# A change to a kernel

A Trainium2 kernel in raw Bass. Each change is traced through the code before it is run; then its result is given, and at the end why.

## The inputs

From the reference program:

~~~python
D_MODEL = 2048
BATCH = 1
SEQ = 256
DEPTH = 1
HEAD_DIM = 128
MOBA_HEADS = 8
MOBA_BLOCK = 256
MOBA_TOPK = 3
DSA_HEADS = 8
IDX_HEADS = 16
IDX_DIM = 64
DSA_TOPK_MAX = 256
D_FF = 4 * D_MODEL
ROPE_THETA = 10000.0
Q_CHUNK = 32
RMS_EPS = 1e-6
MOBA_W = MOBA_HEADS * HEAD_DIM
DSA_W = DSA_HEADS * HEAD_DIM
IN_SIZES = (3 * MOBA_W, 3 * DSA_W, IDX_HEADS * IDX_DIM, IDX_DIM, IDX_HEADS, D_MODEL, D_MODEL)
D_IN = 3 * MOBA_W + 3 * DSA_W + IDX_HEADS * IDX_DIM + IDX_DIM + IDX_HEADS + 2 * D_MODEL
MIX_WIDTH = D_MODEL
DSWA_HEADS = (MIX_WIDTH // 2) // HEAD_DIM
DSWA_CONFIGS = ((128, 1), (512, 4), (2048, 16))
ROT_DIM = HEAD_DIM // 4
ROPE_THETA_2 = 500000.0
MLA_HEADS = (MIX_WIDTH // 2) // HEAD_DIM
Q_LORA_RANK = 512
KV_LORA_RANK = 512
QK_NOPE_DIM = 128
QK_ROPE_DIM = 64
V_HEAD_DIM = 128
D_FF_2 = 4 * D_MODEL
Q_BLOCK = 128
NORM_EPS = 1e-6
NEG_INF = -1e30
A_WIDTH = DSWA_HEADS * HEAD_DIM
IN_COLS = 3 * A_WIDTH + Q_LORA_RANK + KV_LORA_RANK + QK_ROPE_DIM
def setup_inputs(seed=0):
    out = dict(first_inputs(seed))
    for name, value in second_inputs(seed + 1).items():
        if name != "x":
            out[name + "_2"] = value
    return out
def setup_inputs(seed=0):
    import zlib
    import numpy as np
    out = dict(_drawn_inputs(seed))
    spreads = {}
    factors = {'g_pre_mix': 2.67,
     'g_post_mix': 4.01,
     'g_pre_ffn': 6.216,
     'g_post_ffn': 5.18,
     'q_latent_norm_2': 8.0,
     'kv_latent_norm_2': 2.726,
     'norm_attn_post_2': 4.732,
     'norm_mlp_pre_2': 4.114,
     'norm_mlp_post_2': 4.998}
    for name, (base, spread) in spreads.items():
        noise = np.random.default_rng([zlib.crc32(name.encode()), seed]).standard_normal(out[name].shape)
        drawn = base * np.exp(spread * noise) if base else spread * noise
        out[name] = __import__('jax').numpy.asarray(drawn.astype(out[name].dtype))
    for name, factor in factors.items():
        out[name] = (out[name] * factor).astype(out[name].dtype)
    return out
~~~

## The kernel

This version passes the check below. Parts that the changes do not touch are left out, as marked.

~~~python
from collections import deque
from contextlib import ExitStack
import numpy as np
import concourse.bass as bass
from concourse import mybir
ALU = mybir.AluOpType
ACT = mybir.ActivationFunctionType
F32 = mybir.dt.float32
F32R = mybir.dt.float32r
I32 = mybir.dt.int32
AX_X = mybir.AxisListType.X
D = 2048
# ... lines 13 to 20 left out
RAW = 3
RAW_EARLY = 4
RING = 4
# ... lines 24 to 30 left out
SLABS = {
    "qi": ("w_in", 6144, 1024, 0, 16), "kiwi": ("w_in", 7168, 80, 0, 16),
    "qB": ("w_in", 3072, 1024, 0, 16), "kB": ("w_in", 4096, 1024, 0, 16), "vB": ("w_in", 5120, 1024, 0, 16),
    "qA": ("w_in", 0, 1024, 0, 16), "kA": ("w_in", 1024, 1024, 0, 16), "vA": ("w_in", 2048, 1024, 0, 16),
    "ga0": ("w_in", 7248, 1024, 0, 16), "ga1": ("w_in", 8272, 1024, 0, 16),
    "gb0": ("w_in", 9296, 1024, 0, 16), "gb1": ("w_in", 10320, 1024, 0, 16),
    "ya0": ("w_moba_out", 0, 1024, 0, 8), "ya1": ("w_moba_out", 1024, 1024, 0, 8),
    "yb0": ("w_dsa_out", 0, 1024, 0, 8), "yb1": ("w_dsa_out", 1024, 1024, 0, 8),
    "wo0": ("w_o", 0, 1024, 0, 16), "wo1": ("w_o", 1024, 1024, 0, 16),
    "c2": ("w_in_2", 3072, 1024, 0, 16), "kr2": ("w_in_2", 4096, 64, 0, 16),
    "q2": ("w_in_2", 0, 1024, 0, 16), "k2": ("w_in_2", 1024, 1024, 0, 16), "v2": ("w_in_2", 2048, 1024, 0, 16),
    "uq0": ("w_uq_2", 0, 1024, 0, 4), "uq1": ("w_uq_2", 1024, 512, 0, 4),
    "ukv0": ("w_ukv_2", 0, 1024, 0, 4), "ukv1": ("w_ukv_2", 1024, 1024, 0, 4),
    "ob0": ("w_out_2", 0, 1024, 8, 16), "ob1": ("w_out_2", 1024, 1024, 8, 16),
# ... lines 45 to 51 stand in the diff
        SLABS[f"{_n}@{_q}"] = (*SLABS[_n][:3], PHASES[_q], PHASES[_q + 1])
SLABS["qi@0"], SLABS["qi@1"] = (*SLABS["qi"][:3], 0, 2), (*SLABS["qi"][:3], 2, PHASES[2])
for _b, _w1, _w2 in (("f", "w_ff1", "w_ff2"), ("g", "w_up_2", "w_down_2")):
    for _g in range(4):
        for _s in range(2):
            SLABS[f"{_b}u{_g}{_s}"] = (_w1, 2048 * _g + 1024 * _s, 1024, 0, 16)
            SLABS[f"{_b}d{_g}{_s}"] = (_w2, 1024 * _s, 1024, 16 * _g, 16 * _g + 16)
def tall(name):
    return name[0] in "fg" and name[1] == "u" and name[2:] != "00"
def slab_chunks(name):
    _, _, width, k0, k1 = SLABS[name]
# ... lines 63 to 65 left out
    pieces = [list(range(k, min(k + per, k1))) for k in range(k0, k1, per)]
    return [pieces[i:i + 2] for i in range(0, len(pieces), 2)]
def plan():
    out = []
    def mixed(slabs, other, every, skip=0, avoid=False):
        n = -skip
        for s in slabs:
            for i in range(len(slab_chunks(s))):
                out.append(("g", s, i))
# ... lines 75 to 77 left out
                if other and n > 0 and n % every == 0:
                    out.append(other.pop(0))
        assert not other
    def beside(chunks, other, counts):
        for c, n in zip(chunks, counts):
            out.append(c)
            for _ in range(n):
                out.append(other.pop(0))
# ... lines 86 to 93 left out
    mixed(["qi@2", "kiwi", "qB@2", "kB@2", "vB@2", "kA@2", "vA@2"], [], 1)
# ... lines 95 to 101 left out
def blocks_of(event):
# ... lines 103 to 105 left out
    if kind == "s":
        k0, k1 = PHASES[name:name + 2]
# ... lines 108 to 114 left out
def raw_slots(events):
    until = {5: events.index(("g", "kA@2", 0)), 3: events.index(("g", "qA", 0))}
    last, uses, out = {i: -1 for i in range(RAW + RAW_EARLY)}, [0] * (RAW + RAW_EARLY), []
    for n in range(len(events)):
        free = [i for i in last if i < RAW or n < until[5 if i >= 5 else 3]]
        i = min(free, key=last.get)
        uses[i] += 1
        out.append((i, uses[i], last[i]))
        last[i] = n
# ... lines 124 to 128 left out
    def tick(self, *keys):
        self.n += 1
        for k in keys:
            assert self.at.get(k, self.n) == self.n, k
            self.at[k] = self.n
        return self.sem, 1
# ... lines 135 to 144 left out
def work_of(items, engine):
    for item in items:
        if item[0] not in ("PE", "ACT", "DVE"):
            yield item
        elif item[0] == engine:
# ... lines 150 to 179 left out
        self.dma_start, self.memset = eng.dma_start, eng.memset
def segments(task):
    kind = task[0]
    if kind == "rope":
        return {"qi": 4, "q2": 2, "k2": 2, "uq": 2}.get(task[1], 4)
    if kind == "attention":
        return 13 if task[1] == "M" else 12
    return {"rot": 5, "turnx": 1, "ki": 2, "kr": 2, "index": 21, "mix": 4, "srow": 1, "gm": 4, "latents": 5,
            "rest": 5}[kind]
FIRST_EVAC = {"qA": ("index",), "gb0": ("attention", "B"), "v2": ("attention", "M")}
# ... lines 190 to 198 stand in the diff
        side.append([task, 0])
    def steps(k=1):
        while k > 0 and side:
            task, i = side[0]
            if i == segments(task):
# ... lines 204 to 218 stand in the diff
        if room is None:
            slot, before = at["ring"] % RING, slots[at["ring"] % RING]
            slots[slot] = len(pieces)
            at["ring"] += 1
        else:
            slot, before = room, at["done"]
        parts.setdefault(n, []).append(len(pieces))
# ... lines 226 to 236 stand in the diff
    def colsum(n):
        add("colsum", n)
        if events[n][0] == "s":
            for p, (k, _) in enumerate(X_TILES):
                if PHASES[events[n][1]] <= k < PHASES[events[n][1] + 1]:
                    later("turnx", p)
    def flush():
        for n in pending:
            colsum(n)
        pending.clear()
    def products():
        while held:
            add("product", held.popleft())
    def evac(name, t, b):
        if (t, b) == (0, 0) and name in FIRST_EVAC:
            finish(*FIRST_EVAC[name])
        add("evac", name, t, b)
        if name in PRODUCTS:
            held.append((name, t, b))
            if len(held) > 1 and (t, b) != (1, 1):
                add("product", held.popleft())
    def run(name, rate=1, head=None, tail=None, room=None, begin=0, end=None):
        i, total = begin, len(slab_chunks(name))
        width = SLABS[name][2]
        while i < (end or total):
            n = at["pos"]
            assert events[n] == ("g", name, i), (events[n], name, i)
# ... lines 264 to 273 left out
            while nx < len(events) and events[nx][0] != "g":
                if events[nx][2] == 0:
# ... lines 276 to 281 left out
            if hooks is not tail and hooks is not head:
                split(nx)
                if tail is not None and i == total - 4:
                    split(nx + 1, room)
# ... lines 286 to 288 left out
            due = list(pending)
            pending.clear()
            ps = [p for m in range(n, n + many) for p in parts[m]]
            while tiles:
                add("tilelow", *tiles.popleft())
            if width < 128:
                add("thin", name, ps)
                at["done"] = ps[-1]
            elif tall(name):
                add("tile", name, ps, i)
                at["done"] = ps[-1]
                add("tileout", name, i)
                tiles.append((name, i))
                steps(max(1, rate // 2))
            else:
                for t in range(2):
                    for b in range(nb):
                        cut, between = hooks.get((t, b, "within"), (0, None))
                        if cut:
                            add("bank", name, ps[:cut], t, b, i == 0, False)
                            between()
                        add("bank", name, ps[cut:], t, b, i == 0 and not cut, i + many == total)
                        if (t, b) == (1, nb - 1):
                            at["done"] = ps[-1]
# ... lines 313 to 320 left out
            pending.extend(sums)
# ... lines 322 to 330 left out
    def tail_hooks(c, name):
# ... lines 332 to 345 left out
        def norm():
            add("ACT", "evac", name, 1, 0)
            add("norm", c, 0)
            add("DVE", "evac", name, 1, 0)
        def within():
            if c == 0:
                split_piece(at["pos"] + 2, 0, only=("ACT",))
# ... lines 353 to 356 left out
            if c in LATE:
                for j in range(2):
                    split_piece(at["pos"] + 2, j, only=("ACT",))
        def out():
            add("DVE", "total", c, 1)
            add("DVE", "evac", name, 1, 1)
# ... lines 363 to 371 left out
    def after(c, name):
# ... lines 373 to 385 left out
        if c in LATE:
            lows = parts[n + 2]
            add("DVE", "split", lows[0])
            add("PE", "turn", c, 0, 4)
# ... lines 390 to 392 left out
            add("DVE", "low", c, 0, 4)
            add("DVE", "split", lows[1])
# ... lines 395 to 397 left out
        else:
            add("PE", "turn", c, 0, 4)
# ... lines 400 to 402 left out
            add("DVE", "split", parts[n + 2][0])
            add("DVE", "low", c, 0, 4)
            add("total2", c, 1)
            split_piece(n + 2, 1)
# ... lines 407 to 409 left out
        side.appendleft([("rest", c), 0])
        run(name, head=head)
        finish("rest", c)
    def ffn(f, c):
        for g in range(4):
            for s in range(2):
# ... lines 416 to 419 left out
                    add("row", f, 0)
                else:
                    run(f"{f}u{g}{s}")
                if not tall(f"{f}u{g}{s}"):
                    later("gm", f, g, s)
            for s in range(2):
                hooks = None
                if (g, s) == (3, 1):
                    drain()
                    hooks = tail_hooks(1 if f == "f" else 3, f"{f}d31")
                run(f"{f}d{g}{s}", tail=hooks, room=[("M", 0) if f == "f" else ("HT", 0, 0), ("HT", 0, 1)])
# ... lines 431 to 436 stand in the diff
        add("rowvec", n)
    add("xsquare", 0)
    add("xnorm", 0)
    for n in range(3):
        sums(n)
    for p in range(2):
        add("xq", p, 0)
    add("xsquare", 1)
    sums(3)
    add("xsquare", 2)
# ... lines 447 to 451 left out
    split_piece(4, 0, only=("ACT",))
    add("xhalves", 0)
    add("DVE", "split", parts[4][0])
    split_piece(4, 1)
    add("xq", 1, 1)
    add("bank", "qi@0", parts[4], 0, 0, True, True)
    evac("qi@0", 0, 0)
    sums(5, False)
    add("bank", "qi@0", parts[4], 0, 1, True, True)
    add("xturn", 1)
    evac("qi@0", 0, 1)
    sums(6)
    split(7)
    for b in range(2):
        add("bank", "qi@0", parts[4], 1, b, True, True)
        evac("qi@0", 1, b)
    at["done"] = parts[4][-1]
    add("bank", "qB@0", parts[7], 0, 0, True, False)
    for n in (8, 9):
        sums(n)
    add("rowcopy", 9)
    add("bank", "qB@0", parts[7], 0, 1, True, False)
    split_piece(10, 0)
    colsum(9)
    add("xhalves", 1)
    split_piece(10, 1)
    for b in range(2):
# ... lines 479 to 489 stand in the diff
            run("qi@1", end=1)
        flush()
        finish("turnx", X_TILES.index((PHASES[q + 1], 2)))
    run("qi@2")
    later("rope", "qi")
    run("kiwi")
    later("ki")
    later("index")
    for name in FIRST[1:]:
        run(f"{name}@2", 2)
    later("rope", "qB")
    later("rope", "kB")
    later("attention", "B")
    run("qA", 2)
    later("rope", "qA")
    later("rope", "kA")
    later("attention", "A")
# ... lines 507 to 509 left out
    finish("attention", "A")
# ... lines 511 to 513 left out
    later("mix", 0)
    run("ga1")
    finish("mix", 0)
    run("ya1")
    add("row", "mix", 1)
    later("mix", 1)
    later("srow", "mix")
    run("wo0")
    run("wo1", tail=tail_hooks(0, "wo1"), room=[("U", 0, 0), ("U", 0, 1)])
# ... lines 523 to 525 left out
    later("latents")
    run("kr2")
    run("q2")
    finish("latents")
    for name in ("uq0", "uq1", "ukv0", "ukv1"):
        run(name)
    later("rope", "uq")
    later("kr")
    later("attention", "M")
    run("k2")
    later("rope", "q2")
    later("rope", "k2")
    run("v2")
    later("attention", "D")
# ... lines 540 to 542 left out
    finish("attention", "D")
    for s in range(2):
        run(f"oa{s}", tail=tail_hooks(2, "oa1") if s else None, room=[("M", 0), ("HT", 0, 1)])
# ... lines 546 to 550 left out
    assert at["pos"] == len(events) and not side
    return events, items, pieces
LATE = (1, 2)
EARLY_ROOM = ([("M", 3), ("M", 5)], [("M", 1), ("M", 3)], [("M", 1), ("U", 1, 0)])
PRODUCTS = {"fd30": (1, 0), "fd31": (1, 1), "oa0": (2, 0), "oa1": (2, 1), "gd30": (3, 0), "gd31": (3, 1)}
def build(nc, stream, vecs, rows, consts, masks, x_in, pos_in, out):
    ctx = ExitStack()
    def sb(name, shape, dt=F32):
        return ctx.enter_context(nc.sbuf_tensor(name, shape, dt))
    def sem(name):
        return ctx.enter_context(nc.semaphore(f"s_{name}"))
    def signal(name):
        made.append(Signal(sem(name)))
        return made[-1]
    made = []
    raw = [sb(f"raw{i}", [128, 2048]) for i in range(RAW)]
# ... lines 567 to 574 stand in the diff
        MR = early.enter_context(nc.sbuf_tensor("MR", [128, 12 * 1024], F32R))
    M = sb("M", [128, 12 * 1024])
    VT = sb("VT", [128, V_N])
    CT = sb("CT", [128, C_N])
    CAUS = sb("CAUS", [128, 384])
    DB = sb("DB", [128, 384])
    QKT = sb("QKT", [128, 512])
    RT = sb("RT", [128, 512])
    TMP = sb("TMP", [128, 512])
    ACC = sb("ACC", [128, 1792])
    PB, PTB, FIRST_ROW = ACC[:, 1024:1408], ACC[:, 1408:1792], ACC[0:1, 512:1024]
    ONES = sb("ONES", [128, 128])
    KI = sb("KI", [128, 2, 128])
    WI = sb("WI", [128, 2, 16])
    AV = sb("AV", [128, 4, 16])
    SS = sb("SS", [128, 16])
    RS = sb("RS", [128, 8])
    ST = sb("ST", [128, 16])
    ROT = sb("ROT", [128, 288])
    POS = sb("POS", [128, 2], I32)
    TP = sb("TP", [128, 8])
    SUM = sb("SUM", [128, 8])
    RN = sb("RN", [128, 2])
    bank = [ctx.enter_context(nc.psum_tensor(f"ps{i}", [128, 512], F32)) for i in range(8)]
    landed = [sem(f"raw{i}_landed") for i in range(RAW + RAW_EARLY)]
# ... lines 600 to 607 left out
    silu_exp, xq, sine, tail_sq = signal("silu_exp"), signal("xq"), signal("sine"), signal("tail_sq")
    xnorm_v, affine_v = signal("xnorm_v"), signal("affine_v")
    lo, acc, summed, mods = signal("lo"), signal("acc"), signal("summed"), signal("mods")
# ... lines 611 to 616 left out
    events, items, pieces = work_order()
    last_piece = {p["n"]: i for i, p in enumerate(pieces)}
    place = raw_slots(events)
    in_u = {a: [max(n for n, q in enumerate(place) if q[0] == i) for i in slots] for a, slots in (("A", (3, 4)), ("B", (5, 6)))}
    offs, o = [], 0
    for ev in events:
        w = sum(b[3] for b in blocks_of(ev))
        offs.append((o, w))
        o += 128 * w
    def Mu(u, n, pat=None, **kw):
        v = M[:, u * 1024:(u + n) * 1024]
        return v.rearrange(pat, **kw) if pat else v
    def m2(u):
        return Mu(u, 2, "p (t n) -> p t n", t=2)
    def m4(u):
        return Mu(u, 4, "p (t n) -> p t n", t=2)
# ... lines 633 to 639 stand in the diff
        buf, k = {"HT": HT, "U": U}[slot[0]], 8 * slot[1] + 4 * slot[2]
        v = buf[:, k:k + 4, :, :].rearrange("p k h n -> p (k h n)")
        return v[:, 0:w], v[:, 1024:1024 + w]
    PLACE = {"qi": (0, 1024), "qB": (8, 1024), "kB": (10, 1024), "vB": (6, 1024), "kA": (2, 1024), "vA": (4, 1024),
             "qA": (0, 1024), "c2": (4, 1024), "q2": (0, 1024), "k2": (2, 1024), "v2": (4, 1024),
             "uq0": (4, 1536), "uq1": (5, 1536), "ukv0": (8, 2048), "ukv1": (9, 2048)}
    def stage(name):
        base, _, q = name.partition("@")
        if base in PLACE:
            return "first" if q == "0" else "more" if q else "m"
        if name in PRODUCTS:
# ... lines 651 to 654 left out
    def m_dst(name, t, b, width):
        u, row = PLACE[name.partition("@")[0]]
        c = u * 1024 + row * t + 512 * b
        return M[:, c:c + width]
# ... lines 659 to 672 left out
    def lhs(name, k, t):
# ... lines 674 to 681 left out
        if p in ("oa", "ob"):
            return U[:, k], ("o", "D", k) if k < 8 else ("o", "M", k - 8)
# ... lines 684 to 689 left out
    U0 = {"B": 8, "A": 0, "M": 8, "D": 0}
    def uq(t):
        return M[:, 4096 + 1536 * t:4096 + 1536 * t + 1536].rearrange("p (h d) -> p h d", h=8)
    def ukv(t):
        return M[:, 8192 + 2048 * t:8192 + 2048 * t + 2048].rearrange("p (h d) -> p h d", h=8)
    def att_in(A, what, h, t):
        if A == "M":
            return (uq(t)[:, h, 0:128], ukv(t)[:, h, 0:128], ukv(t)[:, h, 128:256])["qkv".index(what)]
        return m2(ATT[A]["qkv".index(what)])[:, t, 128 * h:128 * h + 128]
    def att_bias(A):
        return CAUS if A in "AM" else DB
    def att_ready(A):
        if A == "B":
            return [(roped, ("qB", 3)), (roped, ("kB", 3)), *in_m("vB@2")]
        if A == "A":
            return [(roped, ("qA", 3)), (roped, ("kA", 3)), *in_m("vA@2")]
        if A == "M":
# ... lines 707 to 727 left out
    def tile_place(name, i):
        k = 8 * int(name[3]) + i
        return ("u", name[0], int(name[2]), k), M[:, 2048 + 256 * (i % 4):2304 + 256 * (i % 4)], U[:, k]
    def turn_place(task, seg):
        kind = task[0]
        if kind == "turnx":
# ... lines 734 to 746 left out
    def turn_keys(task, seg):
        kind, k = task[0], turn_place(task, seg)[2]
        if kind == "turnx":
# ... lines 750 to 757 left out
    def arrived(n):
        i, turn, _ = place[n]
        return landed[i], 16 * turn
    def read_last(n):
        return lo(last_piece[n]) if events[n][0] == "g" else acc((n, 1))
    def by_rows(n):
        return events[n][0] == "a" and events[n][1] // D in (2, 5)
    def acc_width(n):
        kind, q, _ = events[n]
        return {"p": 256, "a": 1024}.get(kind) or 256 * (PHASES[q + 1] - PHASES[q])
    def mods_key(n):
        kind, c, _ = events[n]
        if kind == "p":
            return "av", 1, 2 * c
        return ("av", 1, PHASES[c]) if kind == "s" else ("av", c // D - 1, c % D // 128)
    def both_by_pe(n):
        return events[n] == ("p", 1, 0)
# ... lines 775 to 779 left out
    def sync(e):
        e.dma_start(VT[:, :], vecs).then_inc(vec_in, 16)
        e.dma_start(X[:, 0, :], x_in[0, 0:128, :]).then_inc(x_landed[0], 16)
        for n, (off, w) in enumerate(offs):
# ... lines 784 to 786 left out
            i, _, m = place[n]
            if m >= 0:
                if events[m][0] == "p":
# ... lines 790 to 793 left out
            e.dma_start(raw[i][:, 0:w], src).then_inc(landed[i], 16)
# ... lines 795 to 801 left out
    def gpsimd(e):
# ... lines 803 to 821 left out
        e.wait_ge(*halves(("o", "M", 7)))
# ... lines 823 to 825 left out
    def tensor(e):
        free = {b: () for b in range(8)}
        def bank_mm(name, ps, t, b, first, last):
# ... lines 829 to 834 left out
            for p in ps:
                H, L = piece_memory(p)
                ks = pieces[p]["ks"]
                for j, k in enumerate(ks):
# ... lines 839 to 841 left out
                    end = last and k == k1 - 1
# ... lines 843 to 845 left out
                    e.matmul(o, ah, H[:, c:c + bw], start=k == k0, stop=False)
                    e.matmul(o, al, H[:, c:c + bw], start=False, stop=False)
                    e.wait_ge(*lo(p))
                    ins = e.matmul(o, ah, L[:, c:c + bw], start=False, stop=end)
                    if done or end:
                        ins.then_inc(*gemm.tick(*([("piece", p)] if done else []), *([(name, t, b)] if end else [])))
            if last:
                free[2 * t + b] = [evacuated(name, t, b)]
        def thin(name, ps):
# ... lines 855 to 858 left out
            for p in ps:
                H, L = piece_memory(p)
                ks = pieces[p]["ks"]
                for j, k in enumerate(ks):
# ... lines 863 to 867 left out
                    e.matmul(o, H[:, c], a[:, 0, :], start=k == 0, stop=False)
                    e.matmul(o, H[:, c], a[:, 1, :], start=False, stop=False)
                    e.wait_ge(*lo(p))
                    ins = e.matmul(o, L[:, c], a[:, 0, :], start=False, stop=k == 15)
                ins.then_inc(*gemm.tick(("piece", p), *([(name, 0, 0)] if p == ps[-1] else [])))
            free[0] = [(evac_a, (name, 0, 0))]
        def tile(name, ps, i):
# ... lines 875 to 877 left out
            for p in ps:
                H, L = piece_memory(p)
                for j, k in enumerate(pieces[p]["ks"]):
# ... lines 881 to 885 left out
                    e.matmul(o[:, :], H[:, c], a.rearrange("p h n -> p (h n)"), start=k == 0, stop=False)
                    e.wait_ge(*lo(p))
                    ins = e.matmul(o[:, 0:256], L[:, c], a[:, 0, :], start=False, stop=k == 15)
                ins.then_inc(*gemm.tick(("piece", p), *([(name, i)] if p == ps[-1] else [])))
            free[i % 4] = [(evac_v, (name, i))]
        def row_vec(n):
            i = events[n][2]
# ... lines 893 to 897 left out
            for t in range(4):
                k = 4 * i + t
                w = 512 if both_by_pe(n) else 256
                ins = e.matmul(bank[4][0:1, 0:w], VT[:, V_C + k:V_C + k + 1], raw[place[n][0]][:, 512 * t:512 * t + w],
# ... lines 902 to 904 left out
        def column_sums(n):
            e.wait_ge(ones_set, 1)
            if events[n][0] == "p":
# ... lines 908 to 912 left out
                part = events[n][1] == 1
# ... lines 914 to 953 left out
        def x_turn(p):
# ... lines 955 to 964 left out
            ins.then_inc(*turned.tick(("turnx", p)))
            if p < 2:
                free[5] = free[6] = [(halves, ("h", 0, k + nk - 1, 1))]
            else:
                free[b] = [(scaled, ("turnx", p, 0))]
# ... lines 970 to 1020 left out
        def index(task, seg):
            if seg == 1:
                for s, k in free[7]:
                    e.wait_ge(*s(k))
                e.wait_ge(*roped(("ki", 2)))
                for t in range(2):
                    ins = e.transpose(bank[7][:, 128 * t:128 * t + 128], KI[:, t, :], idn)
                ins.then_inc(*turned.tick("ik"))
                free[7] = [(copied, "ik")]
            step = seg - 2
            g = step - 1
            if seg >= 2 and 0 <= g < 8:
                for i in range(2):
                    r, B = slice(64 * i, 64 * i + 64), bank[5 + i]
                    for s, k in free[5 + i]:
                        e.wait_ge(*s(k))
                    e.wait_ge(*copied("ik"))
                    e.wait_ge(*copied(("iq", g)))
                    e.matmul(B[:, 0:128], QKT[r, 0:128], QKT[r, 256:384], start=True, stop=True)
                    e.matmul(B[:, 128:384], QKT[r, 128:256], QKT[r, 256:512], start=True,
                             stop=True).then_inc(*score.tick(("i", g, i)))
                    free[5 + i] = [(copied, ("relu", g, i))]
            if seg >= 2 and 0 <= step < 8:
                for s, k in free[4]:
                    e.wait_ge(*s(k))
                e.wait_ge(*roped(("qi", 3)))
                for t in range(2):
                    ins = e.transpose(bank[4][:, 128 * t:128 * t + 128], m2(0)[:, t, 128 * step:128 * step + 128], idn)
                ins.then_inc(*turned.tick(("iq", step)))
                free[4] = [(copied, ("iq", step))]
        def attention(task, seg):
            A = task[1]
            rope_key = A == "M"
# ... lines 1054 to 1067 left out
            if 0 <= h < 8:
# ... lines 1069 to 1076 left out
                free7.append((halves, ("o", A, h)))
# ... lines 1078 to 1103 left out
            if 0 <= h < 8:
# ... lines 1105 to 1114 left out
                if rope_key:
# ... lines 1116 to 1120 left out
                    free7.append((copied, ("qr", A, h)))
            if free7:
                free[7] = free7
        tasks = {"turnx": turn_x, "gm": turn_u, "mix": turn_mix, "latents": turn_latents, "rest": turn_rest, "ki": ki,
                 "kr": kr, "index": index, "attention": attention}
        for kind, *what in work_of(items, "PE"):
# ... lines 1127 to 1144 left out
    def scalar(e):
        tmp = [None]
        ztile = [None] * 4
        def split(p):
            n, before = pieces[p]["n"], pieces[p]["before"]
            H, _ = piece_memory(p)
            c, w = pieces[p]["c"], pieces[p]["w"]
# ... lines 1152 to 1154 left out
            e.activation(H, raw[place[n][0]][:, c:c + w], ACT.Copy).then_inc(*hi.tick(p))
# ... lines 1156 to 1167 left out
        def float_out(task, seg, scale, shift):
# ... lines 1169 to 1172 left out
            nk = X_TILES[task[1]][1] if task[0] == "turnx" else 2
# ... lines 1174 to 1188 left out
        def row_copy(n):
            w = 512 if events[n][1] else 256
# ... lines 1191 to 1194 left out
        def x_halves(p):
            key, b, k, d = turn_place(("turnx", p), 0)
# ... lines 1197 to 1204 left out
        def turn_x(task, seg):
            k = X_TILES[task[1]][0]
            e.wait_ge(*turned(("turnx", task[1] - 2)))
            for t in range(2):
                x_quarter(task[1], t)
            e.wait_ge(*mods(("av", 1, max(q for q in PHASES if q <= k))))
# ... lines 1211 to 1276 left out
                if t:
                    e.wait_ge(*tail_sq((c, 0, 3)))
                e.activation(Mu(0, 2), X[:, t, :], ACT.Square,
                             accum_out=SS[:, 8 + 4 * t:9 + 4 * t]).then_inc(*tail_sq.tick((c, t, 3)))
            e.wait_ge(*stat(("n", c)))
            e.activation(RN[:, :], RN[:, :], ACT.Sqrt).then_inc(*root.tick(("n", c)))
        def norm(c, t):
            e.wait_ge(*stat(("n", c, t)))
            e.activation(RS[:, t:t + 1], RS[:, t:t + 1], ACT.Sqrt).then_inc(*root.tick(("n", c, t)))
        def total(c, t):
            e.wait_ge(*stat(("tot", c, t)))
# ... lines 1288 to 1296 stand in the diff
            e.wait_ge(*turned(("thin", "kiwi")))
            for t in range(2):
                p = bank[7][:, 128 * t:128 * t + 80]
                e.activation(KI[:, t, 0:64], p[:, 0:64], ACT.Copy).then_inc(*copied.tick(("ki", t)))
                ins = e.activation(WI[:, t, :], p[:, 64:80], ACT.Copy, scale=IDX_SCALE)
                ins.then_inc(*copied.tick(("thin", "kiwi") if t else ("wi", t)))
        def kr(task, seg):
            if seg == 0:
                e.wait_ge(*turned(("thin", "kr2")))
                e.wait_ge(*stat(("rn", 1)))
                for t in range(2):
                    e.activation(KI[:, t, 0:64], bank[7][:, 128 * t:128 * t + 64], ACT.Identity,
                                 scale=RN[:, t:t + 1]).then_inc(*copied.tick(("thin", "kr2") if t else ("kr2", 0)))
        def index(task, seg):
            if seg == 1:
                e.wait_ge(*turned("ik"))
                e.activation(QKT[:, 256:512], bank[7][:, 0:256], ACT.Copy).then_inc(*copied.tick("ik"))
            if seg < 2:
                return
            g = seg - 3
            if 0 <= g < 8:
                for i, R in enumerate((PB, PTB)):
                    e.wait_ge(*score(("i", g, i)))
                    if g:
                        e.wait_ge(*weighed((g - 1, i, 1)))
                    elif i == 0:
                        e.wait_ge(*turned(("thin", "kiwi")))
                    e.activation(R[:, :], bank[5 + i][:, 0:384], ACT.Relu).then_inc(*copied.tick(("relu", g, i)))
            g = seg - 2
            if 0 <= g < 8:
                e.wait_ge(*turned(("iq", g)))
                if g:
                    e.wait_ge(*score(("i", g - 1, 1)))
                e.activation(QKT[:, 0:256], bank[4][:, 0:256], ACT.Copy).then_inc(*copied.tick(("iq", g)))
        def attention(task, seg):
            A = task[1]
            rope_key = A == "M"
            step = seg - 2 if rope_key else seg - 1
            before = {"B": None, "A": "B", "M": "A", "D": "M"}[A]
# ... lines 1336 to 1362 left out
            if 0 <= h < 8:
                for t, (a, b) in enumerate(HALF):
                    e.wait_ge(*maxed((A, h, t)))
                    e.activation(PB[:, a:b], PB[:, a:b], ACT.Exp, bias=ST[:, t:t + 1], scale=-1.0,
                                 accum_out=ST[:, 2 + t:3 + t]).then_inc(*expd.tick((A, h, t)))
# ... lines 1368 to 1384 left out
        def evac(name, t, b):
# ... lines 1386 to 1388 left out
            if kind == "out":
                if name == "wo1" and (t, b) == (0, 0):
                    e.wait_ge(ones_set, 1)
                    e.activation(ST[:, 8:9], ONES[:, 0:1], ACT.Sqrt)
# ... lines 1393 to 1396 left out
            if kind == "add_out":
                c, s = PRODUCTS[name]
                if s == 1 and (t, b) == (0, 0):
                    e.wait_ge(ones_set, 1)
                    e.activation(ST[:, 8:9], ONES[:, 0:1], ACT.Sqrt)
# ... lines 1402 to 1413 left out
            elif kind == "up":
                dst = m2(2 * int(name[3]))[:, t, 512 * b:512 * b + 512]
# ... lines 1416 to 1419 left out
                e.activation(dst, p, ACT.Relu, **kw).then_inc(*evac_a.tick((name, t, b)))
# ... lines 1421 to 1429 left out
        def thin(name, ps):
# ... lines 1431 to 1447 left out
        tasks = {"turnx": turn_x, "gm": turn_const, "mix": turn_const, "latents": turn_latents, "rest": turn_rest,
                 "ki": ki, "kr": kr, "index": index, "attention": attention, "rot": rotary, "rope": mark_tmp}
# ... lines 1450 to 1482 left out
                update(*what)
            elif kind == "norm":
                norm(*what)
            elif kind == "seg" and what[0][0] in tasks:
                tasks[what[0][0]](*what)
                if what[0][0] == "kr":
                    mark_tmp(*what)
                elif what[0] == ("ki",) and what[1] == 1:
                    tmp[0] = roped, ("ki", 1)
    def vector(e):
# ... lines 1493 to 1503 stand in the diff
            ks = {"p": range(4 * i, 4 * i + 4), "s": (i,), "a": (2 * i, 2 * i + 1)}[kind]
            a = ACC[:, 0:w]
            for t, k in enumerate(ks):
                cs = VT[:, V_C + k:V_C + k + 1]
                r = raw[place[n][0]][:, w * t:w * t + w]
                if kind == "p":
                    r = raw[place[n][0]][:, 512 * t + 256:512 * t + 512]
                e.wait_ge(*arrived(n))
                key = (n, 1) if k == ks[-1] else (n, 0, k)
                if k == 0 or (kind == "p" and both_by_pe(n - 1) and t == 0):
                    e.wait_ge(*silu("c"))
# ... lines 1515 to 1520 left out
        def take_shift(slot, vcol, c, nc_, p):
            a = AV[:, slot, c:c + nc_]
            e.wait_ge(vec_in, 16)
            e.tensor_tensor(a, p, VT[:, vcol + c:vcol + c + nc_], ALU.add).then_inc(*mods.tick(("av", slot, c)))
        def take_scale(slot, vcol, gcol, c, nc_, p):
            a = AV[:, slot, c:c + nc_]
            e.wait_ge(vec_in, 16)
            e.tensor_tensor(a, p, VT[:, vcol + c:vcol + c + nc_], ALU.add).then_inc(*mods.tick(("plain", slot, c)))
            e.wait_ge(*mods(("plain", slot, c)))
            e.scalar_tensor_tensor(a, a, 1.0, VT[:, gcol + c:gcol + c + nc_], ALU.add,
                                   ALU.mult).then_inc(*mods.tick(("av", slot, c)))
        def column_sums(n):
            kind, col, _ = events[n]
            part, half = col // D, col % D // 1024
            freed[0] = n
            if by_rows(n):
                g = Mu(4, 2)
                e.wait_ge(row_in[R_GT1 if part == 2 else R_GT2], 16)
                for i in range(2):
                    dst = g[:, 1024 * half + 512 * i:1024 * half + 512 * i + 512]
                    e.wait_ge(*colsum((n, i)))
                    e.tensor_tensor(dst, bank[4 + i][:, :], dst, ALU.add).then_inc(*summed.tick((n, i)))
                return
            e.wait_ge(*colsum((n, 1)))
            if kind != "a":
                k0, nt = (2 * col, 2) if kind == "p" else (PHASES[col], PHASES[col + 1] - PHASES[col])
# ... lines 1547 to 1563 left out
        def low_out(task, seg):
            key, _, _, d = turn_place(task, seg)
            nk = X_TILES[task[1]][1] if task[0] == "turnx" else 2
            f = TMP[:, 0:256 * nk].rearrange("p (k n) -> p k n", k=nk)
            e.wait_ge(*high(key))
            e.tensor_tensor(d[:, :, 1, :], f, d[:, :, 0, :].bitcast(F32),
                            ALU.subtract).then_inc(*halves.tick(*turn_keys(task, seg)))
            tmp[0] = halves, turn_keys(task, seg)[-1]
        def x_halves(p):
            key, _, k, d = turn_place(("turnx", p), 0)
# ... lines 1574 to 1581 left out
            for i in range(2):
                e.wait_ge(*affine_v((p, 0)))
                e.wait_ge(*high((key, i)))
                e.tensor_tensor(d[:, i, 1, :], TMP[:, 256 * i:256 * i + 256], d[:, i, 0, :].bitcast(F32),
                                ALU.subtract).then_inc(*halves.tick(*turn_keys(key, 0)[2 * i:2 * i + 2]))
            tmp[0] = halves, turn_keys(key, 0)[-1]
        def turn_const(task, seg):
            key, b, _, d = turn_place(task, seg)
            e.wait_ge(*high(key))
            e.scalar_tensor_tensor(d[:, :, 1, :], bank[b][:, :].rearrange("p (k n) -> p k n", k=2),
                                   1.0 if task[0] == "gm" else 0.5, d[:, :, 0, :].bitcast(F32), ALU.mult,
                                   ALU.subtract).then_inc(*halves.tick(*turn_keys(task, seg)))
# ... lines 1594 to 1637 left out
        def rope(task, seg):
# ... lines 1639 to 1644 left out
            if name in ("uq", "q2", "k2"):
                e.wait_ge(*angle("rot"))
            if name == "qi":
                rope_part(name, heads(0, 16), 16, 32, icos, isin, seg)
            elif name == "uq":
                rope_part(name, lambda t: uq(t)[:, :, 128:192], 8, 32, lambda t: ROT[:, 48 * t + 16:48 * t + 48],
                          lambda t: ROT[:, 96 + 96 * t + 32:96 + 96 * t + 96], seg)
            elif name in ("q2", "k2"):
                rope_part(name, lambda t: heads(PLACE[name][0])(t)[:, :, 0:32], 8, 16, lambda t: ROT[:, 48 * t:48 * t + 16],
                          lambda t: ROT[:, 96 + 96 * t:96 + 96 * t + 32], seg)
            else:
                rope_part(name, heads(PLACE[name][0]), 8, 64, cos1, sin1, seg)
        def ki(task, seg):
            if seg == 0:
                return
            e.wait_ge(*copied(("thin", "kiwi")))
            for t in range(2):
                rope_part("ki", lambda t: KI[:, t, 0:64].unsqueeze(1), 1, 32, icos, isin, t)
            e.wait_ge(*roped(("ki", 1)))
            e.tensor_copy(KI[:, :, 64:128], KI[:, :, 0:64]).then_inc(*roped.tick(("ki", 2)))
        def kr(task, seg):
            e.wait_ge(*copied(("thin", "kr2")))
            e.wait_ge(*angle("rot"))
# ... lines 1668 to 1674 stand in the diff
                e.tensor_copy(PF, POS[:, :]).then_inc(*angle.tick("pf"))
                e.wait_ge(*angle("pf"))
                for t in range(2):
                    e.tensor_scalar(A[:, 48 * t:48 * t + 48], CT[:, C_FREQ:C_FREQ + 48], PF[:, t:t + 1], None,
                                    ALU.mult).then_inc(*angle.tick(("a", t)))
                e.wait_ge(*angle(("a", 1)))
            turn_by = 0.0 if seg < 2 else 0.25
            if seg in (0, 2):
                if seg == 2:
                    e.wait_ge(*sine(1))
                e.tensor_scalar(K, A, 1.0 / (2.0 * np.pi), turn_by, ALU.mult, ALU.add).then_inc(*angle.tick((seg, 0)))
                e.wait_ge(*angle((seg, 0)))
                e.tensor_scalar(K, K, MAGIC, None, ALU.add).then_inc(*angle.tick((seg, 1)))
                e.wait_ge(*angle((seg, 1)))
                e.tensor_scalar(K, K, -MAGIC, None, ALU.add).then_inc(*angle.tick((seg, 2)))
                src = A
                for i, part in enumerate(TWO_PI_PARTS):
                    e.wait_ge(*angle((seg, 2 + i)))
                    e.scalar_tensor_tensor(R2, K, -part, src, ALU.mult, ALU.add).then_inc(*angle.tick((seg, 3 + i)))
                    src = R2
            elif seg in (1, 3):
                e.wait_ge(*angle((seg - 1, 5)))
                e.tensor_scalar(R2, R2, turn_by * 2.0 * np.pi, None, ALU.add).then_inc(*angle.tick((seg, "shift")))
                e.wait_ge(*angle((seg, "shift")))
                e.tensor_scalar(R2, R2, 3.1415925, -3.1415925, ALU.min, ALU.max).then_inc(*angle.tick((seg, "clip")))
            else:
                rt = ROT[:, 96:288].rearrange("p (t n) -> p t n", t=2)
                si = SI.rearrange("p (t n) -> p t n", t=2)
                e.wait_ge(*sine(3))
                for a, n, c in ((0, 16, 0), (16, 32, 32)):
                    e.tensor_scalar(rt[:, :, c:c + n], si[:, :, a:a + n], -1.0, None,
                                    ALU.mult).then_inc(*angle.tick(("minus", a)))
                    e.tensor_copy(rt[:, :, c + n:c + 2 * n], si[:, :, a:a + n]).then_inc(
                        *angle.tick("rot" if a else ("plus", a)))
        def index(task, seg):
            S = RT[:, 0:384]
            if seg == 2:
                e.wait_ge(caus_in, 16)
                e.tensor_scalar(S, CAUS[:, :], 1.0, None, ALU.mult).then_inc(*weighed.tick("start"))
            g = seg - 3
            if 0 <= g < 8:
                for i, R in enumerate((PB, PTB)):
                    e.wait_ge(*copied(("relu", g, i)))
                    for t, (a, b) in enumerate(HALF):
                        w = WI[:, t, 2 * g + i:2 * g + i + 1]
                        e.wait_ge(weighed.sem, weighed.n)
                        e.scalar_tensor_tensor(S[:, a:b], R[:, a:b], w, S[:, a:b], ALU.mult,
                                               ALU.add).then_inc(*weighed.tick((g, i, t)))
            r = seg - 12
            if 0 <= r < 8:
                e.wait_ge(weighed.sem, weighed.n)
                for t, (a, b) in enumerate(HALF):
                    if r or t:
                        e.wait_ge(picked.sem, picked.n)
                    e.max(TP[:, :], S[:, a:b]).then_inc(*picked.tick((r, t, "top")))
                    e.wait_ge(*picked((r, t, "top")))
                    e.match_replace(S[:, a:b], TP[:, :], S[:, a:b], SENT).then_inc(*picked.tick((r, t)))
            if seg == 20:
                e.wait_ge(*picked((7, 1)))
                e.tensor_scalar(S, S, SENT, -NEG, ALU.is_equal, ALU.mult).then_inc(*picked.tick("is"))
                e.wait_ge(*picked("is"))
                e.tensor_tensor(S, S, CAUS[:, :], ALU.add).then_inc(*picked.tick("in"))
                e.wait_ge(*picked("in"))
                e.tensor_scalar(DB[:, :], S, NEG, None, ALU.add).then_inc(*picked.tick("db"))
        def attention(task, seg):
            A = task[1]
            step = seg - 2 if A == "M" else seg - 1
            scale = MLA_SCALE if A == "M" else SCALE
            if seg == 0 or (A == "M" and seg == 1):
                return
            h = step - 3
            if 0 <= h < 8:
                u = U0[A] + h
                e.wait_ge(*high(("o", A, h)))
                e.tensor_tensor(U[:, u, 1, :], bank[7][:, 0:256], U[:, u, 0, :].bitcast(F32),
                                ALU.subtract).then_inc(*halves.tick(("o", A, h)))
            h = step - 1
            if 0 <= h < 8:
# ... lines 1753 to 1760 left out
                elif A != "B":
                    e.wait_ge(*turned({"A": ("p", "B", 7), "M": ("thin", "kr2"), "D": ("p", "M", 7)}[A]))
                e.wait_ge(*score(("s", A, h)))
                for t, (a, b) in enumerate(HALF):
                    e.tensor_tensor_reduce(PB[:, a:b], bank[5][:, a:b], att_bias(A)[:, a:b], -scale, 3e38, ALU.add, ALU.min,
                                           ST[:, t:t + 1]).then_inc(*maxed.tick((A, h, t)))
                e.wait_ge(*expd((A, h, 1)))
                e.reciprocal(ST[:, 4:6], ST[:, 2:4]).then_inc(*recip.tick((A, h)))
                e.wait_ge(*recip((A, h)))
                for t, (a, b) in enumerate(HALF):
                    e.tensor_scalar(PB[:, a:b], PB[:, a:b], ST[:, 4 + t:5 + t], None,
# ... lines 1772 to 1777 left out
        def weigh(name, s, t, b, dst, src):
# ... lines 1779 to 1785 left out
            e.tensor_tensor(dst, src, g, ALU.mult).then_inc(*product.tick((name, t, b)))
# ... lines 1787 to 1790 left out
        def evac(name, t, b):
# ... lines 1792 to 1798 left out
            if kind == "up":
                dst = m2(2 * int(name[3]))[:, t, 512 * b:512 * b + 512]
                e.wait_ge(*evac_a((name, t, b)))
                e.tensor_tensor(dst, dst, dst, ALU.mult).then_inc(*evac_v.tick((name, t, b)))
# ... lines 1803 to 1806 left out
            if kind == "more":
                dst = m_dst(name, t, b, 512)
                s, k = evacuated(f"{base}@{int(q) - 1}", t, b)
                e.wait_ge(*s(k))
                e.tensor_tensor(dst, p, dst, ALU.add).then_inc(*evac_v.tick((name, t, b)))
# ... lines 1812 to 1816 left out
            elif kind == "branch":
                s = int(name[2])
                dst = y_dst(s, t, b)
                g = m2(6)[:, t, 512 * b:512 * b + 512]
                e.wait_ge(*evac_a(("g" + name[1:], t, b)))
                if name[1] == "b":
                    e.scalar_tensor_tensor(dst, g, 1.0, p, ALU.add, ALU.mult).then_inc(*evac_v.tick((name, t, b)))
# ... lines 1824 to 1827 left out
                e.tensor_tensor(dst, dst, TMP[:, :], ALU.add).then_inc(*mixed.tick((s, t, b)))
                tmp[0] = mixed, (s, t, b)
            else:
                s = int(name[-1])
                dst = y_dst(s, t, b)
# ... lines 1833 to 1836 left out
                else:
                    e.tensor_copy(dst, p).then_inc(*evac_v.tick((name, t, b)))
# ... lines 1839 to 1841 left out
                e.tensor_tensor(dst, p, dst, ALU.add).then_inc(*evac_v.tick((name, t, b)))
# ... lines 1843 to 1853 left out
        def tile_low(name, i):
            key, z, d = tile_place(name, i)
            e.wait_ge(*high(key))
            e.tensor_tensor(d[:, 1, :], z, d[:, 0, :].bitcast(F32), ALU.subtract).then_inc(*halves.tick(key))
# ... lines 1858 to 1892 left out
        def low(c, t, k0):
# ... lines 1894 to 1896 left out
            e.tensor_tensor(HT[:, k, 1, d], f, HT[:, k, 0, d].bitcast(F32),
                            ALU.subtract).then_inc(*halves.tick(*[("h", c + 1, k0 + j, t) for j in range(2)]))
            if (t, k0) == (0, 2):
                tmp[0] = halves, ("h", c + 1, 2, 0)
        row_sums = {"mix": max(n for n, ev in enumerate(events) if ev[0] == "a" and ev[1] // D == 2),
                    "f": max(n for n, ev in enumerate(events) if ev[0] == "a" and ev[1] // D == 5)}
# ... lines 1903 to 1913 left out
        tasks = {"turnx": low_out, "gm": turn_const, "mix": turn_const, "latents": turn_latents, "rest": turn_rest,
                 "ki": ki, "kr": kr, "index": index, "attention": attention, "rot": rotary, "rope": rope,
                 "srow": scale_row}
        for kind, *what in work_of(items, "DVE"):
# ... lines 1918 to 1965 left out
def kernel(**inputs):
# ... lines 1967 to 1978 left out
    for ev in plan():
        parts.append(np.concatenate([a[w][0, 128 * k:128 * k + 128, c0:c0 + width]
# ... lines 1981 to 1993 left out
~~~

## The check

Each version is built for the chip and then run in the instruction-level simulator with its race detector on. The run must end, and the outputs must be finite and agree with the reference within bounds. A version can fail by a data race, a semaphore race, a deadlock, NaN or inf, wrong values, a read of memory that it has not written, or a refusal by the build. The simulator fills memory that was never written with NaN and refuses most reads of bytes that still belong to an earlier tile.

## Change 1, to the kernel above

~~~diff
--- before.py
+++ after.py
@@ -45,7 +45,7 @@
     "oa0": ("w_out_2", 0, 1024, 0, 8), "oa1": ("w_out_2", 1024, 1024, 0, 8),
 }
 FIRST = ("qi", "qB", "kB", "vB", "kA", "vA")
-PHASES = (0, 4, 10, 16)
+PHASES = (0, 4, 9, 16)
 X_TILES = [(k, min(2, k1 - k)) for k0, k1 in zip(PHASES, PHASES[1:]) for k in range(k0, k1, 2)]
 for _n in FIRST:
     for _q in range(3):
@@ -190,9 +190,10 @@
 def work_order():
     events = plan()
     items, pieces, parts = [], [], {}
-    side, held, pending, tiles = deque(), deque(), [], deque()
+    side, held, pending, tiles, lows = deque(), deque(), [], deque(), deque()
     at = {"pos": 0, "ring": 0, "done": None}
     slots = [None] * RING
+    joined = events.index(("g", "qi@2", 0))
     def add(*item):
         items.append(item)
     def later(*task):
@@ -204,15 +205,26 @@
                 side.popleft()
                 continue
             side[0][1] += 1
-            add("seg", task, i)
+            turned_lows()
+            if task[0] == "turnx":
+                for engine in ("PE", "ACT"):
+                    add(engine, "seg", task, i)
+                lows.append(task)
+            else:
+                add("seg", task, i)
             k -= 1
+    def turned_lows():
+        while lows:
+            add("DVE", "seg", lows.popleft(), 0)
     def finish(*task):
         while any(t == task for t, _ in side):
             steps(1)
+        if task in lows:
+            turned_lows()
     def drain():
         while side:
             steps(1)
-    def split_piece(n, j, room=None, only=()):
+    def split_piece(n, j, room=None, only=(), join=False):
         _, name, i = events[n]
         width = 128 if tall(name) else SLABS[name][2]
         chunk = slab_chunks(name)[i]
@@ -226,11 +238,14 @@
         add(*only, "split", len(pieces))
         pieces.append({"n": n, "ks": chunk[j], "width": width, "w": width * len(chunk[j]),
                        "c": sum(width * len(q) for q in chunk[:j]), "slot": slot, "before": before,
-                       "last": j == len(chunk) - 1})
+                       "with": [len(pieces)]})
+        if join and j and slot and pieces[-2]["slot"] == slot - 1:
+            pieces[-1]["with"] = [len(pieces) - 2, len(pieces) - 1]
+            pieces[-2]["with"] = []
     def split(n, room=None):
         if n < len(events) and events[n][0] == "g" and n not in parts:
             for j in range(len(slab_chunks(events[n][1])[events[n][2]])):
-                split_piece(n, j, room and room[j])
+                split_piece(n, j, room and room[j], join=n < joined)
     def ada(n):
         add("ada", n)
         return [n] if events[n][2] == {"s": 15, "p": 3, "a": 7}[events[n][0]] else []
@@ -431,6 +446,7 @@
             if g == 1 and f == "f":
                 add("row", f, 1)
                 later("srow", f)
+                later("rot")
     def sums(n, dve=True):
         if dve:
             add("ada", n)
@@ -479,11 +495,8 @@
         add("bank", "qB@0", parts[7], 1, b, True, False)
     at["done"] = parts[7][-1]
     at["pos"] = 10
-    later("rot")
     for q in range(2):
         for name in FIRST:
-            if (name, q) == ("vA", 0):
-                finish("rot")
             if (name, q) != ("qi", 0):
                 run(f"{name}@{q}", begin=1 if (name, q) in (("qB", 0), ("qi", 1)) else 0)
         if q == 0:
@@ -567,8 +580,7 @@
     with ExitStack() as early:
         raw += [early.enter_context(nc.sbuf_tensor(f"raw{RAW + i}", [128, 2048], F32)) for i in range(RAW_EARLY)]
     U = sb("U", [128, 16, 2, 256], F32R)
-    wh = [sb(f"wh{i}", [128, 1024], F32R) for i in range(RING)]
-    wl = [sb(f"wl{i}", [128, 1024], F32R) for i in range(RING)]
+    wh, wl = sb("wh", [128, RING * 1024], F32R), sb("wl", [128, RING * 1024], F32R)
     HT = sb("HT", [128, 16, 2, 256], F32R)
     X = sb("X", [128, 2, D])
     with ExitStack() as early:
@@ -633,7 +645,7 @@
     def piece_memory(p):
         slot, w = pieces[p]["slot"], pieces[p]["w"]
         if isinstance(slot, int):
-            return wh[slot][:, 0:w], wl[slot][:, 0:w]
+            return wh[:, 1024 * slot:1024 * slot + w], wl[:, 1024 * slot:1024 * slot + w]
         if slot[0] == "M":
             v = MR[:, 2048 * slot[1]:2048 * slot[1] + 2048]
             return v[:, 0:w], v[:, 1024:1024 + w]
@@ -1288,9 +1300,9 @@
             e.activation(RS[:, 4 + t:5 + t], RS[:, 4 + t:5 + t], ACT.Sqrt).then_inc(*root.tick(("tot", c, t)))
         def rotary(task, seg):
             if seg in (1, 3):
-                dst = M[:, 4384:4480] if seg == 1 else ROT[:, 0:96]
+                dst = M[:, 1312:1408] if seg == 1 else ROT[:, 0:96]
                 e.wait_ge(*angle((seg, "clip")))
-                e.activation(dst, M[:, 4288:4384], ACT.Sin).then_inc(*sine.tick(seg))
+                e.activation(dst, M[:, 1216:1312], ACT.Sin).then_inc(*sine.tick(seg))
         def ki(task, seg):
             if seg:
                 return
@@ -1493,11 +1505,17 @@
         tmp = [None]
         freed = [None]
         def split(p):
-            n = pieces[p]["n"]
+            n, ps = pieces[p]["n"], pieces[p]["with"]
+            if not ps:
+                return
             H, L = piece_memory(p)
             c, w = pieces[p]["c"], pieces[p]["w"]
+            if len(ps) == 2:
+                slot = pieces[ps[0]]["slot"]
+                c, w = pieces[ps[0]]["c"], 2 * w
+                H, L = wh[:, 1024 * slot:1024 * slot + w], wl[:, 1024 * slot:1024 * slot + w]
             e.wait_ge(*hi(p))
-            e.tensor_tensor(L, raw[place[n][0]][:, c:c + w], H.bitcast(F32), ALU.subtract).then_inc(*lo.tick(p))
+            e.tensor_tensor(L, raw[place[n][0]][:, c:c + w], H.bitcast(F32), ALU.subtract).then_inc(*lo.tick(*ps))
         def ada(n):
             kind, _, i = events[n]
             w = acc_width(n)
@@ -1668,7 +1686,7 @@
             rope_part("kr", lambda t: KI[:, t, 0:64].unsqueeze(1), 1, 32, lambda t: ROT[:, 48 * t + 16:48 * t + 48],
                       lambda t: ROT[:, 96 + 96 * t + 32:96 + 96 * t + 96], seg)
         def rotary(task, seg):
-            PF, A, K, R2, SI = ST[:, 6:8], M[:, 4096:4192], M[:, 4192:4288], M[:, 4288:4384], M[:, 4384:4480]
+            PF, A, K, R2, SI = ST[:, 6:8], M[:, 1024:1120], M[:, 1120:1216], M[:, 1216:1312], M[:, 1312:1408]
             if seg == 0:
                 e.wait_ge(pos_landed, 16)
                 e.wait_ge(table_in, 16)
~~~

### Trace

1. The diff, hunk by hunk.
 - `PHASES` becomes (0, 4, 9, 16). This alters `X_TILES`, the `@1`/`@2` slabs, the widths of "s" events and the mods keys.
 - `work_order` gains the deque `lows` and the index `joined`.
 - `steps` emits a `turnx` segment for PE and ACT only. The DVE part waits in `lows` for `turned_lows()`. `finish` may flush it.
 - `split_piece` gets `join`. Pieces get "with" and lose "last".
 - `later("rot")` moves from the first phases into `ffn`, and `finish("rot")` goes.
 - `wh`, `wl` become one tensor each, and `piece_memory` follows.
 - `rotary` scratch moves from M 4096:4480 to M 1024:1408, on ACT and DVE.
 - The DVE `split` may cover two pieces, ticking `lo` once.

2. `PHASES`. `X_TILES` is now (0,2),(2,2) | (4,2),(6,2),(8,1) | (9,2),(11,2),(13,2),(15,1), nine tiles p=0..8. The lookups `X_TILES.index((PHASES[q + 1], 2))` give 2 for q=0 and 5 for q=1; both exist. `acc_width` for the last phase is 256*7=1792, exactly `ACC`'s width, and below 2048 of a raw slot. `low_out` uses `256 * nk`, so nk=1 takes TMP 0:256. The key in `turn_x` is the largest phase start <= k: k=8 gives 4, k=15 gives 9, matching `("av", 1, PHASES[c])`. The code of `turn_place` for `turnx` is left out. The width change closes as far as it is printed.

3. Ring with odd piece counts. `qi@1` covers k=2..8, so chunks [2,3],[4,5],[6,7],[8]. Can a joined pair leave the four slots? The condition demands `slot` nonzero and `pieces[-2]["slot"] == slot - 1`, so slots (3,0) never join. With slots (1,2) the columns are 1024:3072 of `wh`, and the raw slice is c=0, w=2048. Both slices are contiguous, and the second piece's "with" is [p-1, p].

4. Ordering of the joined split. It waits `hi(p)` of the second piece. `hi` is ticked by ACT in piece order and ScalarE's queue is strict FIFO, so the first high half is written too. The reuse of `wl` follows ACT's wait on "before", whose printed value is the ring's earlier piece. The second piece's slot predecessor is p-4, older than p-1, so no cycle comes from joining. PE waits `lo(p-1)`, which resolves to the same tick. No further user of "last" is printed. This closes.

5. `rotary` in its new place. M 1024:1408 lies in `m2(0)`, which `fu00` fills. `gm` for f,0,0 stands in the side queue ahead of `rot`, and its DVE segment waits `high`, set after the transpose. The later `fu` tiles live at M from 2048. `rot` has run, at the latest by the `drain()` at (3,1), before the squares into `Mu(0, 2)`. The users of ROT (`uq`, `q2`, `k2`, `kr`) come later and wait `angle("rot")`. This closes.

6. The deferred low half. Question: is every task placed in `lows` emitted for DVE before DVE work that needs PE to have consumed it? `turned_lows()` is called in two places: in `steps`, after an unfinished task is found, and in `finish`, if that very task is in `lows`. When `steps` meets a finished task it does `side.popleft()` and `continue`. If the deque is then empty, the loop ends without a flush.

7. Phase 1 by hand. After q=0, `run("qi@1", end=1)` and `flush()` come. The colsum of the phase-1 "s" event makes tasks turnx 2, 3, 4. Then `finish("turnx", 2)`:
 - turnx 2 is already on PE and ACT by a `steps(1)` in `run("qi@1", end=1)`, lows=[2].
 - turnx 2 is still in `side`, so `steps(1)`: it is popped, turnx 3 is found, low 2 goes to DVE, turnx 3 goes to PE and ACT, lows=[3].
 - turnx 2 is no longer in `side` or in `lows`. The finish ends.

8. Then `run("qi@1", begin=1)` takes chunks [4,5],[6,7],[8]. The first step there flushes low 3, emits turnx 4 on PE and ACT, and leaves lows=[4]. The next step pops turnx 4 and finds `side` empty. Low 4 stays in the Python deque. The exact number of steps per bank is in left-out lines, but it does not matter. With more steps `side` is empty, and with fewer turnx 4 has not even been issued. Low 4 needs another task behind it; the phase-2 "s" event adds one only when its index 15 has been summed, and that sum is spread over later slabs by the plan, whose lines are partly left out.

9. What low 4 produces. `low_out` does `ALU.subtract).then_inc(*halves.tick(*turn_keys(task, seg)))` into `d[:, :, 1, :]`, the low half of k=8. The last chunk of `qi@1` is k=8, and its matmuls use `ah` and `al` of that tile. The PE wait itself is in left-out lines, but `halves` is the signal ticked when the tile is complete. PE therefore stops at bank (`qi@1`,0,0) until `halves` reaches the tick of tile 4.

10. What DVE has in front of low 4. `run` adds the bank, then the evac. The DVE evac of kind "more" does `e.tensor_tensor(dst, p, dst, ALU.add)` on a bank whose completion is the `gemm` tick of (`qi@1`,0,0), given by PE at `end`. VectorE is strict FIFO by the Trainium skill's TensorE page, so DVE sits at that evac and never reaches low 4. PE waits on `halves`, DVE waits on `gemm`.

11. Could another call flush in time? `evac` calls `finish` only for names in `FIRST_EVAC`: qA, gb0, v2. `drain` and `flush` call nothing of the kind except through `steps`. The same picture returns in phase 2: 5 and 6 are emitted, then 7 and 8 follow. Low 8 (k=15) stays in `lows` until `later("rope", "qi")`, after all four evacs of `qi@2`. There no further "s" event exists, so that case does not depend on the plan.

12. Weighing. Geometry, joined splits and the moved `rotary` close. The DVE half of the last `turnx` of a phase is emitted behind an evacuation that depends on it, on every schedule, since it is queue order. The first fault met is PE and DVE waiting on each other at `qi@1`, or at latest at `qi@2`. The remaining doubt is a left-out line of `run` that keeps `side` occupied. Forecast: a deadlock.

Verdict before the run: it deadlocks (chance of passing: 14 in 100).

### Result

The version deadlocked.

~~~text
DeadlockException: Deadlock detected!
simulate(): machine quiescent with 6 timeline(s) still parked — deadlock:
  Core 0: DVE waits for PE, PE waits for DVE.
  Core 0: DVE is stuck at I-4949 (EventSemaphore, just before kernel.py:1829): s_gemm (Sem124) is 46 and must be >= 47. PE I-9782 (Matmult, kernel.py:861) would add 1, but comes 3 instructions after I-9778, where PE is stuck; 993 more instructions would add to it.
  Core 0: PE is stuck at I-9778 (EventSemaphore, just before kernel.py:858): s_halves (Sem149) is 6 and must be >= 7. DVE I-5084 (TensorTensor, kernel.py:1587) would add 1, but comes 84 instructions after I-4949, where DVE is stuck; 201 more instructions would add to it.
  Core 0: PL is stuck at I-1160 (DMACopy, kernel.py:822): s_halves (Sem149) is 6 and must be >= 19. DVE I-5084 (TensorTensor, kernel.py:1587) would add 1, but comes 84 instructions after I-4949, where DVE is stuck; 201 more instructions would add to it.
  Core 0: SP is stuck at I-159 (DMACopy, kernel.py:806): s_acc (Sem145) is 48 and must be >= 49. DVE I-4962 (TensorScalarPtr, kernel.py:1538) would add 1, but comes 9 instructions after I-4949, where DVE is stuck; 139 more instructions would add to it.
  Core 0: ACT is stuck at I-1350 (Activation, kernel.py:1167): s_gemm (Sem124) is 46 and must be >= 50. PE I-9782 (Matmult, kernel.py:861) would add 1, but comes 3 instructions after I-9778, where PE is stuck; 993 more instructions would add to it.
~~~

## Trying a fix

Steps 8 to 10 found it at `qi@1`: DVE I-4949 is the "more" evac of bank (0,0), needing s_gemm 47; PE I-9778 needs s_halves 7, which `low_out` of turnx 4 gives at DVE I-5084. A repair must empty `lows` once `side` runs empty, also for turnx 8.

~~~diff
--- before.py
+++ after.py
@@ -214,4 +214,6 @@
                 add("seg", task, i)
             k -= 1
+        if not side:
+            turned_lows()
     def turned_lows():
         while lows:
~~~

The call of `steps` that pops the finished turnx 4 now emits its DVE half, likely during chunks [4,5] or [6,7], ahead of the evac of `qi@1`. Turnx 8 gets the same in phase 2, and the one-call delay behind ACT stays. No tick or memory is added. The risk lies in what the deadlock hid: the moved `rotary` scratch, the wider last phase, joined splits across odd ring counts, and the unprinted calls of `steps` in `run`. Chance of passing: 80 in 100.

The patched version passed the check.

The run confirms that low 4 and low 8 come out early enough once `steps` empties `lows` on an empty `side`. It was not run on a chip. The patch cures the fault and gives up no part of the change: other low halves still wait for the next call. That the flush falls early enough rests on the unprinted calls in `run`. The moved `rotary` and the joined splits passed together with it.

## Why change 1 failed

The code emits the instructions of PE, ACT and DVE in the order of the items, and the Trainium skill's TensorE page has VectorE strict FIFO and MATMULs in program order. So a low half emitted behind an evac that needs it can never run first. Before the change `add("seg", task, i)` emitted the DVE half together with its PE and ACT parts, whatever stood behind the task. A chip would hang too.

The trace in hindsight. Steps 6 to 10 decided it, and they hold. The result settles the doubt of steps 8 and 12 about left-out lines of `run`: `side` did not keep another task in time. It also settles the unseen PE wait of step 9, which is on `halves`. Step 11's second stall, low 8 behind the evacs of `qi@2`, was not reached, because the first came earlier; the same added lines in `steps` cover it in the patched version. The patched version keeps the new phases, the joined splits and the moved `rotary`, and its pass agrees with steps 2 to 5.

To carry over. When a change defers one engine's share of a task until the next task is emitted, check the last task of every phase: with the queue empty, the share must still be emitted before any instruction on that in-order engine that waits for its consumer.
